# A change to a kernel

A Trainium2 kernel in raw Bass. Each change is traced through the code before it is run; then its result is given, and at the end why.

## The inputs

From the reference program:

~~~python
D_MODEL = 1024
BATCH = 1
SEQ = 1024
DEPTH = 2
GRID_W = 64
CTX_LEN = 256
EPS = 1e-6
F_GROUPS = 4
F_GDIM = 64
F_WIDTH = F_GROUPS * F_GDIM
NA_HEADS = 8
HEAD_DIM = 64
NA_WIDTH = NA_HEADS * HEAD_DIM
NA_WIN_R = 8
NA_WIN_C = 16
ATTN_SCALE = HEAD_DIM ** -0.5
ROPE_BASE = 10000.0
ROPE_HALF = HEAD_DIM // 2
ROPE_PER_AXIS = HEAD_DIM // 4
CONV_WIDTH = 256
CONV_K = 3
N_BRANCH = 3
COL_F = 0
COL_Q = COL_F + F_WIDTH
COL_K = COL_Q + NA_WIDTH
COL_V = COL_K + NA_WIDTH
COL_CX = COL_V + NA_WIDTH
COL_CB = COL_CX + CONV_WIDTH
COL_CC = COL_CB + CONV_WIDTH
COL_G = COL_CC + CONV_WIDTH
IN_WIDTH = COL_G + N_BRANCH * D_MODEL
N_EXPERTS = 16
N_GROUPS = 4
EXPERTS_PER_GROUP = N_EXPERTS // N_GROUPS
TOPK_GROUPS = 1
TOP_K = 2
D_EXPERT = 512
MOE_BLOCK = 128
kernel_name = 'hybrid_fourier_na_conv_grouped_moe_dit'
_drawn_inputs = setup_inputs
def setup_inputs(seed: int = 0) -> dict:
    key = jax.random.key(seed)
    ks = jax.random.split(key, 24)
    D = D_MODEL
    def nrm(k, shape, scale):
        return jax.random.normal(k, shape, jnp.float32) * scale
    return {
        'x': nrm(ks[0], (BATCH, SEQ, D), 1.0),
        'c': nrm(ks[1], (BATCH, D), 1.0),
        'ctx': nrm(ks[2], (BATCH, CTX_LEN, D), 1.0),
        'c_ctx': nrm(ks[3], (D,), 1.0),
        'ada_w': nrm(ks[4], (DEPTH, D, 6 * D), 0.5 * D ** -0.5),
        'ada_b': nrm(ks[5], (DEPTH, 6 * D), 0.02),
        'norm1_g': 1.0 + nrm(ks[6], (DEPTH, D), 0.05),
        'w_in': nrm(ks[7], (DEPTH, D, IN_WIDTH), D ** -0.5),
        'qn_g': 1.0 + nrm(ks[8], (DEPTH, HEAD_DIM), 0.05),
        'kn_g': 1.0 + nrm(ks[9], (DEPTH, HEAD_DIM), 0.05),
        'rpb': nrm(ks[10], (DEPTH, NA_HEADS, 2 * NA_WIN_R - 1, 2 * NA_WIN_C - 1), 0.2),
        'conv_w': nrm(ks[11], (DEPTH, CONV_K, CONV_WIDTH), CONV_K ** -0.5),
        'w_f': nrm(ks[12], (DEPTH, F_WIDTH, D), F_WIDTH ** -0.5),
        'w_na': nrm(ks[13], (DEPTH, NA_WIDTH, D), NA_WIDTH ** -0.5),
        'w_cv': nrm(ks[14], (DEPTH, CONV_WIDTH, D), CONV_WIDTH ** -0.5),
        'w_o': nrm(ks[15], (DEPTH, D, D), D ** -0.5),
        'norm2_g': 1.0 + nrm(ks[16], (DEPTH, D), 0.05),
        'router_w': nrm(ks[17], (D, N_EXPERTS), D ** -0.5),
        'router_b': nrm(ks[18], (N_EXPERTS,), 0.01),
        'w1': nrm(ks[19], (DEPTH, N_EXPERTS, D, D_EXPERT), D ** -0.5),
        'w3': nrm(ks[20], (DEPTH, N_EXPERTS, D, D_EXPERT), D ** -0.5),
        'w2': nrm(ks[21], (DEPTH, N_EXPERTS, D_EXPERT, D), D_EXPERT ** -0.5),
    }
def setup_inputs(seed=0):
    import zlib
    import numpy as np
    out = dict(_drawn_inputs(seed))
    spreads = {}
    factors = {'qn_g': 5.909, 'kn_g': 5.512, 'rpb': 6.499}
    for name, (base, spread) in spreads.items():
        noise = np.random.default_rng([zlib.crc32(name.encode()), seed]).standard_normal(out[name].shape)
        drawn = base * np.exp(spread * noise) if base else spread * noise
        out[name] = __import__('jax').numpy.asarray(drawn.astype(out[name].dtype))
    for name, factor in factors.items():
        out[name] = (out[name] * factor).astype(out[name].dtype)
    return out
~~~

## The kernel

This version passes the check below. Parts that the changes do not touch are left out, as marked.

~~~python
import concourse.bass as bass
from concourse import mybir
from contextlib import ExitStack
import numpy as np
F32 = mybir.dt.float32
F32R = mybir.dt.float32r
I32 = mybir.dt.int32
ALU = mybir.AluOpType
ACT = mybir.ActivationFunctionType
AX = mybir.AxisListType
P = 128
D = 1024
DEPTH = 2
SEQ = 1024
# ... lines 15 to 18 left out
KD = D // P
NTX = SEQ // P
NT = (SEQ + CTX) // P
TOK = SEQ + CTX
F_WIDTH = 256
HEADS = 8
HD = 64
NAW = HEADS * HD
# ... lines 27 to 31 left out
BLOCK_R, BLOCK_C = 8, 16
# ... lines 33 to 37 left out
KS = (0, 256, 768, 1280, 1792, 2560)
EXP = 16
GROUPS = 4
DE = 512
# ... lines 42 to 47 left out
V_RB = V_QG + DEPTH * 4 * HD
V_TOTAL = V_RB + EXP
C_ID = 0
C_DFT = C_ID + P
# ... lines 52 to 58 stand in the diff
A_ATT = A_H + NT * D
A_FT = A_ATT + 4 * TOK
A_YC = A_FT + 2 * TOK
A_R = A_YC + 2 * TOK
A_U = ARENA - NT * F_WIDTH
A_W13 = A_H
A_QK = A_R + 12288
BIAS_SLOT = 2 * LOCAL + CTX
class Count:
    def __init__(self, sem, base=0):
        self.sem, self.base, self.n = sem, base, 0
# ... lines 70 to 75 left out
def hybrid_backbone(nc, a, out):
    with ExitStack() as es:
# ... lines 78 to 80 left out
        banks = [w[:, 512 * i:512 * i + 512] for w in wide for i in range(2)]
# ... lines 82 to 84 left out
        vec = sb("vec", [P, V_TOTAL])
# ... lines 86 to 89 left out
        silu = sb("silu", [P, KD, 2])
        select = sb("select", [P, 2])
        squares = sb("squares", [P, NT])
        state = dict(
# ... lines 94 to 98 left out
            q_rows=nc.dram_tensor("q_rows", [TOK, NAW], F32).ap(),
            k_rows=nc.dram_tensor("k_rows", [TOK, NAW], F32).ap(),
            x_rows=nc.dram_tensor("x_rows", [TOK, D], F32).ap(),
# ... lines 102 to 110 left out
        def sem(name):
            n = names["used"]
            names["used"] += 1
            assert n < STAGE_SEMS
            return stage_semaphores.enter_context(
                nc.semaphore(f"{name}_{names['stage']}", num=sets[names["stage"] % 2][n]))
# ... lines 117 to 129 left out
        def place(at, *dims, dtype=F32):
            skip = at % 8
            start, n = at - skip, int(np.prod(dims)) + skip
            assert start + n <= ARENA
            if (start, n, dtype) not in placed:
                kind = "part" if dtype == F32R else "place"
                placed[start, n, dtype] = nc.alloc_sbuf_tensor_at(f"{kind}_{start}_{n}", [P, n], dtype,
                                                                  offset=arena_base + 4 * start)
            return shaped(placed[start, n, dtype][:, skip:n], dims)
        def part(at, *dims):
            return place(at, *dims, dtype=F32R)
        state["part"] = part
        state["sem"], state["place"], state["clear_last"] = sem, place, clear_last
# ... lines 143 to 157 left out
PLAN_BEFORE = 97
# ... lines 159 to 175 left out
def apart(eng, passed):
    eng.sem_inc(passed, 1)
class Modulations:
    CH = 12
    def __init__(self, s, first, count, weights, rows, order=None):
        self.s, self.weights, self.rows = s, weights, rows
        self.chunks = order or range(first, first + count)
        sem = s["sem"]
        self.loaded = [sem(f"ada_w_loaded_{i}") for i in range(len(weights))]
        self.product, self.copied = sem("mod_product"), sem("mod_rows_copied")
        self.turned, self.kept = sem("mod_turned"), sem("mod_kept")
    def load(self, eng, i):
        layer, chunk = divmod(self.chunks[i], self.CH)
        b = i % len(self.weights)
        if i >= len(self.weights):
            eng.wait_ge(self.product, i - len(self.weights) + 1)
        eng.dma_start(self.weights[b], self.s["a"]["ada_w"][layer, chunk]).then_inc(self.loaded[b], 16)
    def clear_rows(self, dve):
        dve.memset(self.rows, 0.0).then_inc(self.copied, 1)
        dve.wait_ge(self.copied, 1)
    def multiply(self, pe, i):
        b = i % len(self.weights)
        pe.wait_ge(self.loaded[b], 16 * (i // len(self.weights) + 1))
        if i:
            pe.wait_ge(self.copied, 4 * i + 1)
        for h in range(KD // 4):
            for j in range(4):
                mm = pe.matmul(self.s["banks"][6][32 * j:32 * j + 2, :], self.s["silu"][:, 4 * h + j, :],
                               self.weights[b][:, 4 * h + j, :], start=h == 0, stop=h == KD // 4 - 1)
        mm.then_inc(self.product, 1)
    def copy(self, dve, i):
        dve.wait_ge(self.product, i + 1)
        if i:
            dve.wait_ge(self.turned, i)
        for j in range(4):
            dve.tensor_copy(self.rows[32 * j:32 * j + 2], self.s["banks"][6][32 * j:32 * j + 2, :])\
                .then_inc(self.copied, 1)
    def turn(self, pe, i):
        pe.wait_ge(self.copied, 4 * i + 5)
        if i:
            pe.wait_ge(self.kept, i)
        for t in range(4):
            mm = pe.matmul(self.s["banks"][7][:, 2 * t:2 * t + 2], self.rows[:, t * P:(t + 1) * P],
                           self.s["select"][:], start=True, stop=True)
        mm.then_inc(self.turned, 1)
    def keep(self, dve, i):
        layer, chunk = divmod(self.chunks[i], self.CH)
        dve.wait_ge(self.turned, i + 1)
        at = V_ADAB + layer * 48 + 4 * chunk
        dve.tensor_tensor(self.s["mod"][:, layer, 4 * chunk:4 * chunk + 4, :],
                          self.s["banks"][7][:, 0:8].rearrange("p (t w) -> p t w", w=2),
                          self.s["vec"][:, at:at + 4].unsqueeze(2).broadcast_to([P, 4, 2]), ALU.add)\
            .then_inc(self.kept, 1)
FIRST_CHUNKS = 4
# ... lines 230 to 236 stand in the diff
    HI, LO, U = part(A_H, NT, KD, P), part(A_X, NT, KD, P), place(A_U, NT, F_WIDTH)
    X, XN = place(A_H, NT, D), place(A_X, NT, D)
    F, Q, K, V = range(4)
    width = [256, 512, 512, 512]
    raw_at, hi_at = w_rows_at()
    at = A_ATT
# ... lines 243 to 269 stand in the diff
    work = first + second
    N1 = len(first)
    NF = sum(c == F for c, _ in first)
# ... lines 273 to 280 stand in the diff
        sem("v_rows")
# ... lines 282 to 284 left out
    s_sc, s_b, s_bc = sem("scale1_done"), sem("norm_rows"), sem("norm_rows_copied")
# ... lines 286 to 294 stand in the diff
    def load_weights(sp, c):
        w = s["a"]["w_rows"]
        sp.dma_start(raw[c], w[layer, :, KS[c] * KD:KS[c] * KD + width[c] * KD].rearrange("p (k n) -> p k n", k=KD))\
            .then_inc(s_w[c], 16)
    with nc.Block() as block:
        @block.sync
        def _(sp):
            s["clear_last"](sp)
            if layer == 0:
                def load_x(t):
# ... lines 305 to 323 stand in the diff
                    sp.dma_start(X[:, t], s["x_rows"][t * P:(t + 1) * P]).then_inc(s_x[t], 16)
                used = sp.value_load(s["plan"][0:1, PLAN_USED:PLAN_USED + 1], min_val=1, max_val=48)
                sp.wait_ge(s["y_added"], (used + 1) // 2 * 32 + 32)
                apart(sp, s_go)
                for t in range(NT):
                    if t >= 5:
                        sp.wait_ge(s_y[t % 5], 16)
                    sp.dma_start(XN[:, t], s["acc"][t * P:(t + 1) * P]).then_inc(s_y[t % 5], 16)
                sp.dma_start(trig, s["a"]["trig"]).then_inc(s_trig, 16)
# ... lines 333 to 342 left out
            for m, (c, t) in enumerate(second):
                if (c, t) == (K, 1):
                    sp.wait_ge(s_mm, N1 + m - 1)
                    for i in range(4):
                        rows = slice(i % 2 * 4, i % 2 * 4 + 4)
# ... lines 348 to 359 left out
        def _(pe):
            def broadcast(n):
                v, w, h = rows[n]
                if v == 0:
                    pe.wait_ge(s_sc, 2)
                if n >= 4:
                    pe.wait_ge(s_bc, n - 3)
                src = (scale1[:], mod[:, layer, 0:KD, :], mod[:, max(layer - 1, 0), 5 * KD:6 * KD, :])[v]
                broadcast_columns(s, pe, [src[:, 4 * h + j, w:w + 1] for j in range(4)], banks[n % 4]).then_inc(s_b, 1)
            def turn(t):
                pe.wait_ge(s_xn, t + 1)
                if t >= 2:
                    pe.wait_ge(s_lo, 2 * t - 2)
                for h in range(2):
                    for j in range(4):
                        mm = pe.transpose(banks[4 + 2 * (t % 2) + h][:, j * P:(j + 1) * P],
                                          XN[:, t, (4 * h + j) * P:(4 * h + j + 1) * P], s["ident"][:])
                    mm.then_inc(s_turn, 1)
            def product(n):
                c, t = work[n]
                m = n - N1
                if m < 0:
                    bank = n % 4
                    if n >= 4:
# ... lines 384 to 390 stand in the diff
                    bank = (4 + m) % 8
                    if m == 0:
                        pe.wait_ge(s_lo, 2 * NT)
                    elif m == 4:
                        pe.wait_ge(s_free, NF)
                        pe.wait_ge(s_vc, NT)
# ... lines 397 to 420 stand in the diff
            turn(0)
            for t in range(NT):
                if (F, t) in place_of:
                    product(place_of[F, t])
                if t + 1 < NT:
                    turn(t + 1)
                product(place_of[V, t])
            for n in range(N1, len(work)):
                product(n)
# ... lines 430 to 436 stand in the diff
                v, w, h = rows[n]
                act.wait_ge(s_b, n + 1)
                act.activation((gain, shift, g2)[v][w][:, h * 512:(h + 1) * 512], banks[n % 4][:], ACT.Copy)\
                    .then_inc(s_bc, 1)
            def measure(t):
# ... lines 442 to 453 left out
            def copy_turned(t):
                if layer:
                    act.wait_ge(s_xst[t % 4], 16 * (t // 4 + 1))
                for h in range(2):
                    act.wait_ge(s_turn, 2 * t + h + 1)
                    act.activation(HI[:, t, 4 * h:4 * h + 4].rearrange("p a b -> p (a b)"),
                                   banks[4 + 2 * (t % 2) + h][:], ACT.Copy).then_inc(s_hi, 1)
            def copy_f(t):
                n = place_of[F, t]
                act.wait_ge(s_mm, n + 1)
                act.activation(U[:, t], banks[n % 4][:, 0:256], ACT.Copy).then_inc(s_free, 1)
            def copy_v(t):
                n = place_of[V, t]
                act.wait_ge(s_mm, n + 1)
                if t >= 4:
# ... lines 469 to 500 stand in the diff
                copy_turned(t)
# ... lines 502 to 507 stand in the diff
                    for k in range(KD):
                        round_weights(Q, k)
# ... lines 510 to 514 left out
            for m, (c, t) in enumerate(second):
# ... lines 516 to 522 left out
                act.activation(hroot[:, m % 2], ssum[:, m % 2], ACT.Sqrt, bias=s["eps"][:, 0:1],
                               scale=1.0 / HD).then_inc(s_rt, 1)
        @block.vector
        def _(dve):
            def leave_weights(c, k):
                dve.wait_ge(s_whi, split_at[c] + k + 1)
                dve.tensor_tensor(wlo[c][:, k], raw[c][:, k], whi[c][:, k].bitcast(F32), ALU.subtract)\
                    .then_inc(s_wlo, 1)
# ... lines 531 to 552 stand in the diff
                    dve.wait_ge(s_hi, 2 * t + h + 1)
                    at = slice(4 * h, 4 * h + 4)
# ... lines 555 to 559 left out
            def scale_gain():
                gains = vec[:, V_N1 + layer * KD:V_N1 + (layer + 1) * KD]
                dve.tensor_scalar(scale1[:], mod[:, layer, KD:2 * KD, :], 1.0, None, ALU.add).then_inc(s_sc, 1)
                dve.wait_ge(s_sc, 1)
# ... lines 564 to 598 stand in the diff
            dve.wait_ge(s_trig, 16)
            dve.tensor_scalar(gq, vec[:, RQ:RQ + HD], HD ** -0.5, None, ALU.mult).then_inc(s_tab, 1)
            for j in range(4):
                g = vec[:, RQ + j * HD:RQ + (j + 1) * HD].unsqueeze(1).broadcast_to([P, NTX, HD])
                if j < 2:
                    dve.tensor_scalar(tabs[:, j], trig[:, j % 2], HD ** -0.5, None, ALU.mult).then_inc(s_tab, 1)
                    dve.wait_ge(s_tab, 2 + 2 * j)
                    dve.tensor_tensor(tabs[:, j], tabs[:, j], g, ALU.mult).then_inc(s_tab, 1)
                else:
                    dve.tensor_tensor(tabs[:, j], trig[:, j % 2], g, ALU.mult).then_inc(s_tab, 1)
# ... lines 609 to 636 left out
        def _(pool):
# ... lines 638 to 640 left out
            for m, (c, t) in enumerate(second):
# ... lines 642 to 653 left out
                if t < NTX:
                    rots += 2
                    pool.wait_ge(s_rot, rots)
                    pool.tensor_tensor(res[r], res[r], rot[b], ALU.add).then_inc(s_res, 1)
# ... lines 658 to 664 stand in the diff
    nc, sem, place, vec, banks = s["nc"], s["sem"], s["place"], s["vec"], s["banks"]
    part = s["part"]
# ... lines 667 to 673 stand in the diff
    xc = [place(at + UW + i * 512, 512) for i in range(2)]
    y = place(A_R + 4 * KD * W + 4096, TOK)
    spans = [(0, 512, 1), (512, 512, 1)] + ([] if last else [(1024, 256, 3)])
    work = [(j, sp) for j in range(2) for sp in spans]
    ada_at = {}
    if layer == 0:
        ada = Modulations(s, FIRST_CHUNKS, CONV_CHUNKS, [place(A_ATT, KD, 512), place(A_R + 4 * KD * W, KD, 512)],
# ... lines 681 to 683 left out
    s_ahead = sem("cosines_loaded")
    s_whi, s_wlo, s_mm, s_zero = sem("weights_hi"), sem("weights_lo"), sem("conv_product"), sem("conv_zeros")
    s_x, s_g, s_u, s_y = sem("conv_x"), sem("conv_gate"), sem("conv_u"), sem("conv_y")
    NW = len(spans)
    with nc.Block() as block:
# ... lines 689 to 698 left out
        def _(pe):
            turn = None
# ... lines 701 to 780 left out
    nc, sem, place, banks = s["nc"], s["sem"], s["place"], s["banks"]
    U, FT = place(A_U, NT, F_WIDTH), place(A_FT, 2, TOK)
    H = SEQ // 2
    at = A_R
# ... lines 785 to 792 left out
    at = A_R + 16384
# ... lines 794 to 797 left out
    s_small, s_mm, s_ab, s_fm, s_f, s_odd = sem("dft_small_loaded"), sem("dft_product"), sem("dft_copied"), \
        sem("dft_channels"), sem("ft_written"), sem("odd_copied")
    modulate = layer == 0
    if modulate:
        ada = Modulations(s, FIRST_CHUNKS + CONV_CHUNKS, FOURIER_CHUNKS, ada_weights, place(A_ATT + 4096, 512))
# ... lines 803 to 913 left out
    place = s["place"]
    qs, ks = place(A_QK, NT, P), place(A_QK + TOK, NT, P)
    return qs, ks, [place(A_QK + 2 * TOK + i * BIAS_SLOT, BIAS_SLOT) for i in range(3)]
def load_queries_and_keys(s, sp, pair, last, q_loaded, k_loaded):
    qs, ks, _ = attention_inputs(s)
# ... lines 919 to 921 left out
        rows = s["q_rows"][rb * 512:(rb + 1) * 512, cols].rearrange("(r b c) d -> b r c d", r=BLOCK_R, b=4)
# ... lines 923 to 927 left out
    to = attention_inputs(s)[2][(pair * 6 + k) % 3]
# ... lines 929 to 932 left out
    nc, sem, place, banks, wide, ident = s["nc"], s["sem"], s["place"], s["banks"], s["wide"], s["ident"]
    ATT = place(A_ATT, PAIRS, TOK)
    at = A_R
# ... lines 936 to 944 left out
    qs, ks, bias = attention_inputs(s)
    at = A_QK + 2 * TOK + 3 * BIAS_SLOT
# ... lines 947 to 964 left out
    s_zero, s_q, s_k = sem("bias_zeros"), sem("q_loaded"), sem("k_loaded")
    s_v = [sem(f"v_loaded_{b}") for b in range(2)]
    s_bias = [sem(f"bias_loaded_{i}") for i in range(3)]
# ... lines 968 to 972 left out
    s_pv, s_at, s_ahead = sem("weighted"), sem("normalised"), sem("gate_weights_loaded")
# ... lines 974 to 1241 left out
GATE_W_AT = (A_QK, A_R + KD * TOK, A_QK + TOK)
def load_gate_weights(s, sp, layer, chunk, q, loaded):
    at, n = q * KD + sum(BRANCH_KS[:q]), KD + BRANCH_KS[q]
# ... lines 1245 to 1247 left out
    nc, sem, place, banks, part = s["nc"], s["sem"], s["place"], s["banks"], s["part"]
# ... lines 1249 to 1252 left out
    at = A_R + KD * TOK
    wb = [place(GATE_W_AT[q], KD + branches[q][1], P) for q in range(3)]
    wlo = [part(GATE_W_AT[q], KD, P) for q in range(3)]
    whi = [part(at + 4608 + q * 1024, KD, P) for q in range(3)]
# ... lines 1257 to 1265 left out
    s_zero, s_fill = sem("zeros"), sem("slots_filled")
# ... lines 1267 to 1317 left out
            def round_weights(i, q):
                act.wait_ge(s_w[q], i * 16 + 16)
                act.activation(whi[q], wb[q][:, 0:KD], ACT.Copy).then_inc(s_whi, 1)
# ... lines 1321 to 1332 left out
            def leave_weights(i, q):
                dve.wait_ge(s_whi, i * 3 + (q + 1))
                dve.tensor_tensor(wlo[q], wb[q][:, 0:KD], whi[q].bitcast(F32), ALU.subtract).then_inc(s_wlo, 1)
# ... lines 1336 to 1372 left out
        mm = pe.matmul(bank[:, j * P:(j + 1) * P], col.broadcast_to([P, P]), s["ident"][:], start=True, stop=True)
    return mm
def mix_and_route(s, layer, last):
    nc, sem, place, vec, mod, banks, part = (s[k] for k in ("nc", "sem", "place", "vec", "mod", "banks", "part"))
# ... lines 1377 to 1379 left out
    at = A_R + KD * TOK
    wo = [place(A_ATT, KD, 512), place(at, KD, 512)]
    wlo = [part(A_ATT, KD, 512), part(at, KD, 512)]
    whi = [part(A_ATT + 4096, KD, 512), part(at + 4096, KD, 512)]
    g1 = place(A_ATT + 8192, 2, D)
    X, H2 = [place(i * D, D) for i in range(3)], [place((3 + i) * D, D) for i in range(3)]
    mul, add = place(6 * D, 2, D), place(8 * D, 2, D)
    HT2 = [place(A_H + t * D, KD, P) for t in range(NQ)]
    junk = [place(A_H + t * D, D) for t in range(NQ)]
    at = A_R + KD * TOK + 8192
# ... lines 1390 to 1400 left out
        at, size = free[0], int(np.prod(dims))
# ... lines 1402 to 1406 left out
    hi, both, top, mark = cell(8, 2), cell(8, 2), cell(8), cell(8)
# ... lines 1408 to 1410 left out
    nb, acc, nbr, cmp, cols, before = cell(8), cell(EXP), cell(EXP), cell(EXP), cell(8), cell(EXP)
# ... lines 1412 to 1417 left out
    s_b, s_bc, s_sh, s_mul, s_one = sem("mod_rows"), sem("mod_rows_copied"), sem("scale2"), sem("scale2_gain"), \
        sem("ones")
    s_mm, s_t, s_x = sem("out_product"), sem("gated_out"), sem("x_updated")
    s_sq, s_rt, s_r, s_a, s_h2 = sem("squares2"), sem("root2"), sem("rstd2"), sem("rows_scaled2"), sem("h2_ready")
# ... lines 1422 to 1427 left out
    s_sent, s_zero, s_w1 = s["pool_dma_sem"]("tokens_sent"), sem("no_tokens_before"), sem("w1_loaded")
# ... lines 1429 to 1473 left out
            def broadcast(n):
                v, w, h = broadcasts[n]
                if v == 1:
                    pe.wait_ge(s_sh, 1)
                if n >= 4:
                    pe.wait_ge(s_bc, n - 3)
                src = (mod[:, layer, 2 * KD:3 * KD, :], sc2, mod[:, layer, CB:CB + KD, :])[v]
                broadcast_columns(s, pe, [src[:, 4 * h + j, w:w + 1] for j in range(4)], banks[4 + n % 4])\
                    .then_inc(s_b, 1)
# ... lines 1483 to 1494 left out
            def turn(t):
                pe.wait_ge(s_h2, t + 1)
                if t == 0:
                    pe.wait_ge(s_bc, len(broadcasts))
                else:
                    pe.wait_ge(s_tc, 2 * t)
                for h in range(2):
                    for j in range(4):
                        mm = pe.transpose(banks[4 + h][:, j * P:(j + 1) * P],
                                          H2[t % 3][:, (4 * h + j) * P:(4 * h + j + 1) * P], s["ident"][:])
                    mm.then_inc(s_tn, 1)
# ... lines 1506 to 1561 left out
            def round_weights(h, k):
                if h and k % 4 == 0:
                    act.wait_ge(s_w[k // 4], 16)
                act.activation(whi[h][:, k], wo[h][:, k], ACT.Copy).then_inc(s_whi, 1)
# ... lines 1566 to 1578 left out
            def norm(t):
                act.wait_ge(s_x, updated(t))
                act.activation(junk[t], X[t % 3], ACT.Square, accum_out=sq[:, t:t + 1]).then_inc(s_sq, 1)
                act.wait_ge(s_sq, t + 1)
                act.activation(root[:, t:t + 1], sq[:, t:t + 1], ACT.Sqrt, bias=s["eps"][:, 0:1], scale=1.0 / D)\
                    .then_inc(s_rt, 1)
            def copy_rows(n):
                v, w, h = broadcasts[n]
                act.wait_ge(s_b, n + 1)
                act.activation((g1, mul, add)[v][:, w, h * 512:(h + 1) * 512], banks[4 + n % 4][:], ACT.Copy)\
                    .then_inc(s_bc, 1)
# ... lines 1590 to 1614 left out
            def leave_weights(h, k):
                dve.wait_ge(s_whi, h * KD + k + 1)
                dve.tensor_tensor(wlo[h][:, k], wo[h][:, k], whi[h][:, k].bitcast(F32), ALU.subtract)\
                    .then_inc(s_wlo, 1)
            def update(t, h):
                n, cs = order(t, h), slice(h * 512, (h + 1) * 512)
                dve.wait_ge(s_mm, n + 1)
                if n >= 2:
                    dve.wait_ge(s_x, n - 1)
                dve.tensor_tensor(tmp[n % 2], banks[n % 4][:], g1[:, t // NTX, cs], ALU.mult).then_inc(s_t, 1)
                if h == 0:
                    dve.wait_ge(s_xl[t % 3], 16 * (t // 3 + 1))
                dve.wait_ge(s_t, n + 1)
                dve.tensor_tensor(X[t % 3][:, cs], X[t % 3][:, cs], tmp[n % 2], ALU.add).then_inc(s_x, 1)
            def norm(t):
                w = t // NTX
                dve.wait_ge(s_rt, t + 1)
                dve.reciprocal(rstd[:, t:t + 1], root[:, t:t + 1]).then_inc(s_r, 1)
                dve.wait_ge(s_r, t + 1)
                if t >= 3:
                    dve.wait_ge(s_hst[t % 3], 16 * (t // 3))
                    dve.wait_ge(s_tn, 2 * (t - 2))
                dve.scalar_tensor_tensor(H2[t % 3], X[t % 3], rstd[:, t:t + 1], mul[:, w], ALU.mult, ALU.mult)\
                    .then_inc(s_a, 1)
                dve.wait_ge(s_a, t + 1)
                dve.tensor_tensor(H2[t % 3], H2[t % 3], add[:, w], ALU.add).then_inc(s_h2, 1)
# ... lines 1641 to 1777 left out
def experts(s, layer, last):
    nc, sem, place, banks, part = s["nc"], s["sem"], s["place"], s["banks"], s["part"]
    MAXB = ((SEQ if last else TOK) * 2 + EXP * (P - 1)) // P
    ROUNDS = (MAXB + 1) // 2
    w13 = place(A_W13, 2, 2 * KD, DE)
    wlo, whi = part(A_W13, 2, 2 * KD, DE), part(A_W13 + 16384, 2, 2 * KD, DE)
    w2 = place(A_W13 + 32768, 2, DE // P, D)
    at = 0
# ... lines 1786 to 1798 left out
    s_w2 = [sem("w2_loaded_even"), sem("w2_loaded_odd")]
# ... lines 1800 to 1806 stand in the diff
    s_tx, s_xh, s_xl, s_h1, s_h3, s_sl, s_g = sem("slots_turned"), sem("slots_hi"), sem("slots_lo"), \
        sem("w1_product"), sem("w3_product"), sem("silu"), sem("gated")
    s_tg, s_gc, s_3c, s_done = sem("gated_turned"), sem("gated_copied"), sem("w3_product_copied"), sem("stores_done")
    s_y, s_yc, s_sp = sem("w2_product"), sem("y_copied"), sem("loads_passed")
# ... lines 1811 to 1819 left out
    with nc.Block() as block:
        @block.sync
        def _(sp):
# ... lines 1823 to 1825 left out
            for e in range(EXP):
# ... lines 1827 to 1843 left out
                if e >= 2:
                    sp.wait_ge(s_w2[b], 16 * (e // 2 + 1))
                    sp.wait_ge(s_y, before * 2 + 2)
                    apart(sp, s_sp)
                sp.dma_start(w2[:, b], s["a"]["w2"][layer, e]).then_inc(s_w2[b], 16)
            done = sp.value_load(plan[0:1, PLAN_BEFORE + EXP:PLAN_BEFORE + EXP + 1], min_val=0, max_val=MAXB + 2)
            for s_product in (s_h1, s_h3):
# ... lines 1851 to 1863 stand in the diff
                sp.wait_ge(s_w2[b], 16 * (EXP // 2 + 1))
        @block.tensor
        def _(pe):
            pe.sem_inc(s_h1, 1)
            pe.sem_inc(s_h3, 1)
            pe.sem_inc(s_y, 2)
# ... lines 1870 to 1988 left out
        def _(dve):
            dve.sem_inc(s_split, 2 * PIECES)
            with dve.Fori(0, EXP - 1, 2) as e:
                for b in range(2):
                    for i in range(PIECES):
                        at = slice(i * PK, (i + 1) * PK)
                        dve.wait_ge(s_w13[b][i], e * 8 + 16)
                        dve.tensor_copy(whi[:, b, at], w13[:, b, at]).then_inc(s_whi, 1)
                        dve.wait_ge(s_whi, e * PIECES + (b * PIECES + i + 1))
# ... lines 1998 to 2003 stand in the diff
            def leave_turned(half, b, n):
                pool.wait_ge(s_xh, n * 4 + (2 * half + 6))
                at = slice(4 * half, 4 * half + 4)
                pool.tensor_tensor(xlo[b][:, at], xraw[b][:, at], xhi[b][:, at].bitcast(F32), ALU.subtract)\
                    .then_inc(s_xl, 1)
            def gate(n):
                pool.wait_ge(s_sl, n + 2)
                pool.wait_ge(s_3c, n + 2)
                pool.tensor_tensor(gl, h3, sl, ALU.mult).then_inc(s_g, 1)
# ... lines 2013 to 2050 left out
def combine(s, layer, last):
    nc, sem, place, mod, banks = s["nc"], s["sem"], s["place"], s["mod"], s["banks"]
    X, Y = place(A_H, NT, D), place(A_X, NT, D)
    g2 = place(A_H + NT * D, D)
    s_y = [sem(f"y_rows_{t}") for t in range(NTX)]
    s_b, s_g, s_t3, s_x, s_out, s_go = sem("g2_rows"), sem("g2_copied"), sem("gated_by_g2"), sem("x_done"), \
        sem("out_stored"), sem("adds_passed")
    with nc.Block() as block:
# ... lines 2059 to 2077 left out
        def _(sp):
# ... lines 2079 to 2087 left out
            sp.wait_ge(s_out, 16 * NTX)
def _constants():
# ... lines 2090 to 2099 left out
    d = np.stack([np.cos(angle), np.sin(angle)]).reshape(2, 2, P, CTX).transpose(2, 1, 0, 3)
# ... lines 2101 to 2106 stand in the diff
                          (t % GRID_W).astype(np.float32)[:, None] * inv], 1).astype(np.float32)
# ... lines 2108 to 2113 left out
def _routing():
# ... lines 2115 to 2122 left out
    rows = np.zeros((P, NT, 2, 2), np.int32)
    rows[..., 0] = (np.arange(P)[:, None] + P * np.arange(NT))[:, :, None]
# ... lines 2125 to 2141 left out
def kernel(**inputs):
    import concourse.bacc as bacc
    from concourse.bass_utils import run_bass_kernel_spmd as run
    def arr(name):
        return np.asarray(inputs[name])
    def columns(v):
        return v.reshape(-1, P).T
    vectors = np.zeros((P, V_TOTAL), np.float32)
    vectors[:, V_C:V_C + 2 * KD:2] = columns(arr("c")[0])
    vectors[:, V_C + 1:V_C + 2 * KD:2] = columns(arr("c_ctx"))
    for layer in range(DEPTH):
# ... lines 2153 to 2163 left out
    consts, trig, dft = _constants()
    routing, info_rows, info_empty = _routing()
    w_in = arr("w_in").reshape(DEPTH, KD, P, -1).transpose(0, 2, 1, 3)
    rows = [w_in[:, :, :, a:b].reshape(DEPTH, P, -1) for a, b in zip(KS[:4], KS[1:5])]
# ... lines 2168 to 2177 left out
    data = dict(
        x=arr("x"), ctx=arr("ctx"), vectors=vectors, consts=consts, routing=routing, info_rows=info_rows, info_empty=info_empty, trig=trig, dft=dft,
        ada_w=arr("ada_w").reshape(DEPTH, KD, P, 12, 512).transpose(0, 3, 2, 1, 4),
# ... lines 2181 to 2186 stand in the diff
    )
    nc = bacc.Bacc("TRN2", target_bir_lowering=False, num_devices=1)
# ... lines 2189 to 2196 left out
~~~

## The check

Each version is built for the chip and then run in the instruction-level simulator with its race detector on. The run must end, and the outputs must be finite and agree with the reference within bounds. A version can fail by a data race, a semaphore race, a deadlock, NaN or inf, wrong values, a read of memory that it has not written, or a refusal by the build. The simulator fills memory that was never written with NaN and refuses most reads of bytes that still belong to an earlier tile.

## Change 1, to the kernel above

~~~diff
--- before.py
+++ after.py
@@ -52,7 +52,8 @@
 C_DCTX = C_DFT + 4 * P
 C_SEL = C_DCTX + 4 * CTX
 C_ALT = C_SEL + 2
-C_TOTAL = C_ALT + 2
+C_PICK = C_ALT + 2
+C_TOTAL = C_PICK + 4 * P
 ARENA = 51904
 A_X = 0
 A_H = A_X + NT * D
@@ -230,7 +231,7 @@
 CONV_CHUNKS = 16
 FOURIER_CHUNKS = 2 * Modulations.CH - FIRST_CHUNKS - CONV_CHUNKS
 def w_rows_at():
-    base = (6144, 12288, 0, 8192), (0, 16384, 4096, 2048)
+    base = (6144, 14336, 6144, 8192), (12288, 18432, 10240, 22528)
     return [[A_ATT + at for at in part] for part in base]
 def arrive_and_project(s, layer, last):
     nc, sem, place, part, vec, mod, banks = (s[k] for k in ("nc", "sem", "place", "part", "vec", "mod", "banks"))
@@ -243,27 +244,27 @@
     raw = [place(raw_at[c], KD, width[c]) for c in range(4)]
     wlo = [part(raw_at[c], KD, width[c]) for c in range(4)]
     whi = [part(hi_at[c], KD, width[c]) for c in range(4)]
-    split_at = {F: 0, V: KD, Q: 2 * KD, K: 3 * KD}
-    at += 20480
-    res = [place(at + i * 512, 512) for i in range(4)]
-    ada_rows = place(at, 512)
-    at += 2048
+    split_at = {F: 0, V: KD, Q: 2 * KD, K: 3 * KD} if layer == 0 else {Q: 0, K: KD}
     trig = place(at, 2, NTX, HD)
     tabs = place(at + 1024, 4, NTX, HD)
-    gq = place(at + 3072, HD)
-    at += 3136
+    pick, gain1 = place(at + 1024, 4, P), place(at + 1536, D)
+    at += 3072
     rows_of = [[place(at + v * D, D) for v in range(3)], [place(hi_at[Q] + v * D, D) for v in range(3)]]
     gain, shift, g2 = ([rows_of[w][v] for w in range(2)] for v in range(3))
     junk = place(at + 2 * D, D)
     sqb = [place(at + i * 512, 512) for i in range(2)]
     xr = [place(at + 1024 + i * 512, 512) for i in range(2)]
     rot = [place(at + 2048 + i * 512, 512) for i in range(2)]
-    at += 3072
+    at = A_ATT + 26624
+    res = [place(at + i * 512, 512) for i in range(4)]
+    partial = place(at, 4, 512)
+    at += 2048
+    gq = place(at + 80, HD)
     ssum = place(at, 2, HEADS)
     hroot = place(at + 16, 2, HEADS)
     rinv = place(at + 32, 2, HEADS)
     root, rstd = place(at + 48, NT), place(at + 64, NT)
-    assert at + 80 <= A_U
+    assert at + 80 + HD <= A_U
     sq, scale1 = s["squares"], s["scale1"]
     first = [(c, t) for t in range(NT) for c in (F, V) if c == V or not last or t < NTX]
     second = [(Q, t) for t in range(NTX if last else NT)] + [(K, t) for t in range(NT)]
@@ -273,8 +274,11 @@
     place_of = {item: n for n, item in enumerate(work)}
     rows = [(v, w, h) for v in ([] if layer == 0 else [2]) + [0, 1] for w in range(2) for h in range(2)]
     NR = len(rows)
-    def row_copies(v, w):
-        return rows.index((v, w, 1)) + 1
+    def wait_rows(eng, v, w, halves=2):
+        if layer == 0:
+            eng.wait_ge((s_gain, s_bc)[v], 2 * w + halves)
+        else:
+            eng.wait_ge(s_bc, rows.index((v, w, 1)) + 1)
     s_w = [sem(f"w_in_{'FQKV'[c]}_loaded") for c in range(4)]
     s_x, s_st = {t: sem(f"x_loaded_{t}") for t in range(NTX if layer else 0, NT)}, [sem(f"stored_{i}") for i in range(4)]
     s_trig, s_tab, s_mm, s_free, s_vc = sem("trig_loaded"), sem("tables"), sem("row_product"), sem("f_rows"), \
@@ -286,9 +290,11 @@
     s_x2, s_xroot, s_rstd, s_a, s_xn = sem("x_squared"), sem("x_root"), sem("x_rstd"), sem("x_scaled"), sem("x_normed")
     s_turn, s_hi, s_lo, s_ahead = sem("turned"), sem("hi"), sem("lo"), sem("conv_weights_loaded")
     if layer == 0:
-        weights = [place(raw_at[Q], KD, 512), place(hi_at[Q], KD, 512), place(A_X, KD, 512), place(A_X + 4096, KD, 512)]
-        ada = Modulations(s, 0, FIRST_CHUNKS, weights, ada_rows, (2, 3, 0, 1))
+        weights = [place(a, KD, 512) for a in (raw_at[Q], hi_at[Q], hi_at[V], A_X + 4 * D)]
+        s_ada = [sem(f"ada_w_loaded_{i}") for i in range(FIRST_CHUNKS)]
         s_vec, s_small, s_silu, s_eps = sem("vectors_loaded"), sem("small_loaded"), sem("silu_done"), sem("eps_set")
+        s_zero, s_bias, s_prod, s_part, s_part2, s_gain = sem("partials_cleared"), sem("ada_bias_loaded"), \
+            sem("mod_product"), sem("partials_copied"), sem("partials_copied_too"), sem("gain_rows")
     else:
         s_y, s_go = [sem(f"y_loaded_{t}") for t in range(5)], sem("adds_passed")
         s_gy, s_up, s_xst = sem("gated_by_g2"), sem("x_updated"), [sem(f"x_stored_{i}") for i in range(4)]
@@ -305,19 +311,22 @@
                     rows = s["a"]["x"][0][t * P:(t + 1) * P] if t < NTX else \
                         s["a"]["ctx"][0][(t - NTX) * P:(t - NTX + 1) * P]
                     sp.dma_start(X[:, t], rows).then_inc(s_x[t], 16)
-                ada.load(sp, 0)
-                ada.load(sp, 1)
+                def load_ada(i):
+                    sp.dma_start(weights[i], s["a"]["ada_w"][0, (2, 3, 0, 1)[i]]).then_inc(s_ada[i], 16)
+                sp.dma_start(vec[:], s["a"]["vectors"]).then_inc(s_vec, 16)
+                load_ada(0)
+                load_ada(1)
                 load_x(0)
-                ada.load(sp, 2)
-                ada.load(sp, 3)
+                load_ada(2)
+                load_ada(3)
                 load_weights(sp, F)
                 load_x(1)
                 load_weights(sp, V)
                 for t in range(2, NT):
                     load_x(t)
-                    if t == 4:
+                    if t == 6:
                         sp.dma_start(trig, s["a"]["trig"]).then_inc(s_trig, 16)
-                sp.wait_ge(ada.product, FIRST_CHUNKS)
+                sp.wait_ge(s_prod, FIRST_CHUNKS)
                 load_weights(sp, Q)
             else:
                 for t in range(NTX, NT):
@@ -384,7 +393,8 @@
                         was = work[n - 4][0]
                         pe.wait_ge(s_free if was == F else s_vc, sum(k == was for k, _ in work[:n - 3]))
                     else:
-                        pe.wait_ge(s_bc, NR)
+                        wait_rows(pe, 0, 1)
+                        wait_rows(pe, 1, 1)
                     if c == F or last and t >= NTX:
                         pe.wait_ge(s_lo, 2 * t + 2)
                 else:
@@ -397,24 +407,41 @@
                     elif m >= 8:
                         pe.wait_ge(s_xr, m - 7)
                 for k in range(KD):
-                    if t == 0:
+                    if t == 0 and c in split_at:
                         pe.wait_ge(s_whi, split_at[c] + k + 1)
                         pe.wait_ge(s_wlo, split_at[c] + k + 1)
                     mm = split_product(pe, banks[bank][:, 0:width[c]], (HI[:, t, k, :], LO[:, t, k, :]),
                                        (whi[c][:, k], wlo[c][:, k]), k == 0, k == KD - 1)
                 mm.then_inc(s_mm, 1)
+            def modulate(i):
+                pe.wait_ge(s_ada[i], 16)
+                for k in range(KD):
+                    for j in range(4):
+                        if k % 4 == j:
+                            mm = pe.matmul(banks[4 + i][32 * j:32 * j + 2, :], s["silu"][:, k, :], weights[i][:, k, :],
+                                           start=k < 4, stop=k >= 4)
+                mm.then_inc(s_prod, 1)
+            def pick_rows(n):
+                v, w, h = rows[n]
+                i = 2 * v + h
+                pe.wait_ge(s_part, 2 * i + 2)
+                pe.wait_ge(s_part2, 2 * i + 2)
+                if v:
+                    pe.wait_ge(s_gain, n - 3)
+                pe.matmul(banks[n % 4][:], pick[:, 2 * v + w], partial[:, i], start=True, stop=True).then_inc(s_b, 1)
             if layer == 0:
                 pe.wait_ge(s_silu, 1)
-                pe.wait_ge(s_small, 32)
-                for i in range(FIRST_CHUNKS):
-                    ada.multiply(pe, i)
-                    ada.turn(pe, i)
-                    if i == 1:
-                        for n in range(4):
-                            broadcast(n)
-                pe.wait_ge(ada.kept, FIRST_CHUNKS)
-            for n in range(NR if layer else 4, NR):
-                broadcast(n)
+                modulate(0)
+                modulate(1)
+                pe.wait_ge(s_small, 48)
+                pe.wait_ge(s_bias, 48)
+                for n in range(4):
+                    pick_rows(n)
+                modulate(2)
+                pick_rows(4)
+                modulate(3)
+                for n in range(5, NR):
+                    pick_rows(n)
             if layer:
                 for n in range(NR):
                     broadcast(n)
@@ -430,7 +457,7 @@
         @block.scalar
         def _(act):
             def round_weights(c, k):
-                if k == 0 and (layer == 0 or c in (Q, K)):
+                if k == 0:
                     act.wait_ge(s_w[c], 16)
                 act.activation(whi[c][:, k], raw[c][:, k], ACT.Copy).then_inc(s_whi, 1)
             def copy_rows(n):
@@ -469,32 +496,41 @@
                     act.wait_ge(s_st[t % 4], 16 * (t // 4))
                 act.activation(res[t % 4], banks[n % 4][:], ACT.Copy).then_inc(s_vc, 1)
             if layer == 0:
-                act.dma_start(vec[:], s["a"]["vectors"]).then_inc(s_vec, 16)
+                def copy_partials(i):
+                    act.wait_ge(s_prod, i + 1)
+                    for j in (2, 3):
+                        act.activation(partial[32 * j:32 * j + 2, i], banks[4 + i][32 * j:32 * j + 2, :], ACT.Copy)\
+                            .then_inc(s_part2, 1)
                 act.dma_start(s["ident"][:], s["a"]["consts"][:, C_ID:C_ID + P]).then_inc(s_small, 16)
-                act.dma_start(s["select"][:], s["a"]["consts"][:, C_SEL:C_SEL + 2]).then_inc(s_small, 16)
+                act.dma_start(pick, s["a"]["consts"][:, C_PICK:C_PICK + 4 * P].rearrange("p (a b) -> p a b", b=P))\
+                    .then_inc(s_small, 16)
+                act.dma_start(gain1, s["a"]["norm1_rows"]).then_inc(s_small, 16)
+                act.dma_start(s["select"][:], s["a"]["consts"][:, C_SEL:C_SEL + 2]).then_inc(s_bias, 16)
+                act.wait_ge(s_zero, 2)
+                act.dma_start(partial[2:3, 0:2], s["a"]["ada_b"][0:1, 2 * 512:4 * 512]
+                              .rearrange("o (c n) -> o c n", n=512)).then_inc(s_bias, 16)
+                act.dma_start(partial[2:3, 2:4], s["a"]["ada_b"][0:1, 0:2 * 512]
+                              .rearrange("o (c n) -> o c n", n=512)).then_inc(s_bias, 16)
                 act.wait_ge(s_vec, 16)
                 act.activation(s["silu"][:], vec[:, V_C:V_C + 2 * KD].rearrange("p (k w) -> p k w", w=2),
                                ACT.Silu).then_inc(s_silu, 1)
                 act.wait_ge(s_eps, 1)
+                copy_partials(0)
+                copy_partials(1)
                 measure(0)
-                for n in range(6):
-                    copy_rows(n)
+                copy_partials(2)
+                copy_rows(4)
+                copy_partials(3)
+                copy_rows(5)
                 for k in range(KD):
                     round_weights(F, k)
-                for n in range(6, NR):
-                    copy_rows(n)
+                copy_rows(6)
+                copy_rows(7)
                 measure(1)
             else:
-                for n in range(4):
-                    copy_rows(n)
-                for k in range(KD):
-                    round_weights(F, k)
-                for k in range(KD):
-                    round_weights(V, k)
-                for n in range(4, NR):
+                for n in range(NR):
                     copy_rows(n)
                 measure(0)
-                measure(1)
             for t in range(NT):
                 if t and (F, t - 1) in place_of:
                     copy_f(t - 1)
@@ -502,6 +538,8 @@
                 if layer == 0 and t == 0:
                     for k in range(KD):
                         round_weights(V, k)
+                if layer and t == 0:
+                    measure(1)
                 if t + 2 < NT:
                     measure(t + 2)
                 if t == NT - 1:
@@ -531,22 +569,25 @@
             def update(t):
                 dve.wait_ge(s_y[t % 5], 16 * (t // 5 + 1))
                 if t == 0:
-                    dve.wait_ge(s_bc, row_copies(2, 1))
+                    wait_rows(dve, 2, 1)
                 dve.tensor_tensor(XN[:, t], XN[:, t], g2[t // NTX], ALU.mult).then_inc(s_gy, 1)
                 if t >= NTX:
                     dve.wait_ge(s_x[t], 16)
                 dve.wait_ge(s_gy, t + 1)
                 dve.tensor_tensor(X[:, t], X[:, t], XN[:, t], ALU.add).then_inc(s_up, 1)
-            def norm(t):
+            def scale(t):
                 w = t // NTX
                 dve.wait_ge(s_xroot, t + 1)
                 dve.reciprocal(rstd[:, t:t + 1], root[:, t:t + 1]).then_inc(s_rstd, 1)
                 dve.wait_ge(s_rstd, t + 1)
-                dve.wait_ge(s_bc, row_copies(0, w))
+                wait_rows(dve, 0, w)
                 dve.scalar_tensor_tensor(XN[:, t], X[:, t], rstd[:, t:t + 1], gain[w], ALU.mult, ALU.mult)\
                     .then_inc(s_a, 1)
+            def norm(t):
+                w = t // NTX
+                scale(t)
                 dve.wait_ge(s_a, t + 1)
-                dve.wait_ge(s_bc, row_copies(1, w))
+                wait_rows(dve, 1, w)
                 dve.tensor_tensor(XN[:, t], XN[:, t], shift[w], ALU.add).then_inc(s_xn, 1)
             def leave_turned(t):
                 for h in range(2):
@@ -564,35 +605,49 @@
                 dve.tensor_tensor(scale1[:], scale1[:], gains.unsqueeze(2).broadcast_to([P, KD, 2]),
                                   ALU.mult).then_inc(s_sc, 1)
             if layer == 0:
+                def copy_partials(i):
+                    dve.wait_ge(s_prod, i + 1)
+                    for j in (0, 1):
+                        dve.tensor_copy(partial[32 * j:32 * j + 2, i], banks[4 + i][32 * j:32 * j + 2, :])\
+                            .then_inc(s_part, 1)
+                dve.memset(partial, 0.0).then_inc(s_zero, 1)
+                dve.wait_ge(s_zero, 1)
+                dve.memset(partial[0:4], 1.0).then_inc(s_zero, 1)
                 dve.memset(s["eps"][:], EPS).then_inc(s_eps, 1)
-                ada.clear_rows(dve)
-                dve.wait_ge(s_vec, 16)
-                for i in range(FIRST_CHUNKS):
-                    ada.copy(dve, i)
-                    ada.keep(dve, i)
-                    if i == 1:
-                        dve.wait_ge(ada.kept, 2)
-                        scale_gain()
-                norm(0)
+                dve.wait_ge(s_zero, 2)
+                copy_partials(0)
+                copy_partials(1)
+                dve.wait_ge(s_small, 48)
+                for n in range(4):
+                    _, w, h = rows[n]
+                    dve.wait_ge(s_b, n + 1)
+                    cs = slice(h * 512, (h + 1) * 512)
+                    dve.tensor_tensor(gain[w][:, cs], banks[n][:], gain1[:, cs], ALU.mult).then_inc(s_gain, 1)
+                scale(0)
+                copy_partials(2)
+                copy_partials(3)
+                dve.wait_ge(s_a, 1)
+                wait_rows(dve, 1, 0)
+                dve.tensor_tensor(XN[:, 0], XN[:, 0], shift[0], ALU.add).then_inc(s_xn, 1)
                 for k in range(KD):
                     leave_weights(F, k)
             else:
                 scale_gain()
-                for c in (F, V):
-                    for k in range(KD):
-                        leave_weights(c, k)
                 update(0)
+                norm(0)
                 update(1)
-                norm(0)
             for t in range(NT):
-                if layer and t + 2 < NT:
+                if layer and 0 < t < NT - 2:
                     update(t + 2)
                 leave_turned(t)
+                if layer and t == 0:
+                    update(2)
                 if t + 1 < NT:
                     norm(t + 1)
                 if layer == 0 and t == 0:
                     for k in range(KD):
                         leave_weights(V, k)
+            dve.wait_ge(s_trig, 16)
             for k in range(KD):
                 leave_weights(Q, k)
             RQ = V_QG + layer * 4 * HD
@@ -658,7 +713,7 @@
                 else:
                     pool.sem_inc(s_res, 1)
 def conv_weights(s):
-    return s["place"](A_R, 2, KD, 3 * P)
+    return s["place"](A_R + 6 * KD * P, 2, KD, 3 * P)
 def cosines(s):
     return s["place"](A_ATT, NTX, SEQ // 2)
 def conv_branch(s, layer, last):
@@ -667,7 +722,7 @@
     HI, LO, YC = part(A_H, NT, KD, P), part(A_X, NT, KD, P), place(A_YC, 2, TOK)
     W = 3 * P
     wb = conv_weights(s)
-    wlo, whi = part(A_R, 2, KD, W), part(A_R + 2 * KD * W, 2, KD, W)
+    whi, wlo = part(A_R, 2, KD, W), part(A_R + 2 * KD * W, 2, KD, W)
     at = A_ATT + 4096 + 512
     UW = TOK + 4
     u = place(at, UW)
@@ -1800,7 +1855,8 @@
     s_whi, s_split = sem("w13_hi"), sem("w13_split")
     s_xb = [s["pool_dma_sem"](f"slots_loaded_{q}") for q in range(2)]
     s_add = s["y_added"] = s["pool_dma_sem"]("y_added")
-    s_ahead, s_free = sem("next_stage_loaded"), sem("even_slot_passed")
+    s_ahead, s_free = [sem(f"next_{name}_loaded") for name in ("x", "f", "v")], sem("even_slot_passed")
+    s_nhi, s_nlo = sem("next_hi"), sem("next_lo")
     s_ig, s_is = ([sem(f"{name}_{q}") for q in range(2)] for name in ("tokens_to_load", "tokens_to_add"))
     togather, toadd = s["togather"], s["toadd"]
     weight = [t[:].bitcast(F32)[:, 1:2] for t in toadd]
@@ -1851,13 +1907,13 @@
                 sp.wait_ge(s_product, done + 1)
                 apart(sp, s_free)
             sp.dma_start(place(A_H, NT, D)[:, 0:NTX], s["x_rows"][0:SEQ].rearrange("(t p) d -> p t d", p=P))\
-                .then_inc(s_ahead, 16)
+                .then_inc(s_ahead[0], 16)
             if not last:
-                for c, n in ((0, F_WIDTH), (3, NAW)):
+                for i, (c, n) in enumerate(((0, F_WIDTH), (3, NAW))):
                     sp.dma_start(place(w_rows_at()[0][c], KD, n),
                                  s["a"]["w_rows"][layer + 1, :, KS[c] * KD:KS[c] * KD + n * KD]
-                                 .rearrange("p (k n) -> p k n", k=KD)).then_inc(s_ahead, 16)
-            sp.wait_ge(s_ahead, 16 if last else 48)
+                                 .rearrange("p (k n) -> p k n", k=KD)).then_inc(s_ahead[1 + i], 16)
+            sp.wait_ge(s_ahead[0], 16)
             for b in range(2):
                 for i in range(PIECES):
                     sp.wait_ge(s_w13[b][i], 16 * (EXP // 2))
@@ -1998,6 +2054,16 @@
                         dve.tensor_tensor(wlo[:, b, at], w13[:, b, at], whi[:, b, at].bitcast(F32), ALU.subtract)\
                             .then_inc(s_split, 1)
             dve.wait_ge(s_split, (EXP + 2) * PIECES)
+            if not last:
+                raw_at, hi_at = w_rows_at()
+                pieces = [(0, F_WIDTH, slice(0, KD))] + [(3, NAW, slice(k, k + 4)) for k in (0, 4)]
+                for i, (c, n, ks) in enumerate(pieces):
+                    raw, hi, lo = place(raw_at[c], KD, n), part(hi_at[c], KD, n), part(raw_at[c], KD, n)
+                    dve.wait_ge(s_ahead[min(i, 1) + 1], 16)
+                    dve.tensor_copy(hi[:, ks], raw[:, ks]).then_inc(s_nhi, 1)
+                    dve.wait_ge(s_nhi, i + 1)
+                    dve.tensor_tensor(lo[:, ks], raw[:, ks], hi[:, ks].bitcast(F32), ALU.subtract).then_inc(s_nlo, 1)
+                dve.wait_ge(s_nlo, len(pieces))
         @block.gpsimd
         def _(pool):
             pool.sem_inc(s_g, 1)
@@ -2101,6 +2167,9 @@
     c[:, C_DCTX:C_DCTX + 4 * CTX] = d.reshape(P, 4 * CTX)
     c[:, C_SEL:C_SEL + 2] = np.arange(P)[:, None] % 32 == np.arange(2)
     c[:, C_ALT:C_ALT + 2] = 1 - 2 * (np.arange(P)[:, None] % 2)
+    for v in range(2):
+        for w in range(2):
+            c[[w, 32 + w, 64 + w, 96 + w, 2] + [3] * (1 - v), C_PICK + (2 * v + w) * P:C_PICK + (2 * v + w + 1) * P] = 1
     t = np.arange(SEQ)
     inv = np.power(np.float32(10000.0), -np.arange(HD // 4, dtype=np.float32) / np.float32(HD // 4))
     ang = np.concatenate([(t // GRID_W).astype(np.float32)[:, None] * inv,
@@ -2181,6 +2250,7 @@
         w_rows=np.concatenate(rows, 2), w_conv=w_conv.reshape(DEPTH, P, 2, KD, 3 * P),
         w_gates=np.concatenate(parts, 3), bias=bias,
         w_o=arr("w_o").reshape(DEPTH, KD, P, 2, 512).transpose(0, 3, 2, 1, 4),
+        ada_b=arr("ada_b"), norm1_rows=np.repeat(arr("norm1_g")[0:1], P, 0),
         norm2_rows=np.repeat(arr("norm2_g")[:, None], P, 1),
         router_w=arr("router_w").reshape(KD, P, EXP).transpose(1, 0, 2),
         w13=w13.reshape(DEPTH, EXP, P, 2 * KD, DE), w2=arr("w2").reshape(DEPTH, EXP, DE // P, P, D).transpose(0, 1, 3, 2, 4),
~~~

### Trace

1. Hunks in order.
- Constants: `C_PICK` adds 4*P columns to consts.
- `w_rows_at`: new raw and hi offsets.
- arrive layout: `trig`, `tabs`, `pick`, `gain1`, `res`, `partial`, `gq` move or appear; `split_at` depends on layer; `wait_rows` replaces `row_copies`.
- Semaphores: `ada` replaced by `s_ada`, `s_zero`, `s_bias`, `s_prod`, `s_part`, `s_part2`, `s_gain`.
- SP: `vec` load moves here; four ada loads carry no wait; Q waits `s_prod`.
- PE: `modulate` into banks 4..7, `pick_rows` into banks 0..3.
- ACT and DVE: partial copies, gain rows, and in layer 1 no F/V split.
- conv: wb moves 6144 words up; whi and wlo swap.
- experts: three `s_ahead` semaphores; DVE splits the next layer's F and V.
- Host: pick matrix, `ada_b`, `norm1_rows`.

2. Layout, in words relative to A_ATT=20480. Raw F is 6144..8192, raw V 8192..12288, hi F 12288..14336, raw Q 14336..18432, hi Q 18432..22528, hi V 22528..26624. Trig is 0..1024, tabs 1024..3072 (pick 1024..1536 and gain1 1536..2560 beneath), rows_of[0] 3072..6144, and res/partial 26624..28672. The small cells end at 28672+144=28816, absolute 49296, against A_U=51904-2560=49344. It fits by 48 words. `rows_of[1]` lies in hi Q at 18432..21504, and raw K (6144..10240) and hi K (10240..14336) cover raw F, raw V and hi F.

3. Is `weights[1]` (hi Q) overwritten by gain[1] while PE reads it? The DVE write waits `s_b` ≥ 3, and PE issues picks after `modulate(1)`; matmuls complete in program order. `weights[2]` (hi V) is overwritten by `round_weights(V)` after `copy_turned(0)`, which follows `turn(0)`, itself after every pick. `weights[3]` is XN tiles 4..7; DVE reaches norm(4) only after `wait_rows(dve, 1, 0)`, so after `s_b` 6, and `pick_rows(5)` follows `modulate(3)`. Raw Q waits `sp.wait_ge(s_prod, FIRST_CHUNKS)`. All four are ordered.

4. Are all bytes of `partial` written? `dve.memset(partial, 0.0)`, then `s_zero` 1, then ones in rows 0..3, then `s_zero` 2. ACT waits `s_zero` 2 before the bias DMAs into row 2; DVE waits 2 before rows 0..1 and 32..33. ACT writes rows 64..65 and 96..97. Row 3 stays 1. PE waits `s_bias` 48 (three DMAs) and `s_part`, `s_part2` at 2i+2. No byte read by the K=128 pick is unwritten.

5. Values. Chunk order (2,3,0,1) puts scale in i=0,1 and shift in i=2,3. The bias slices `2*512:4*512` and `0:2*512` match. The pick columns sum rows w, 32+w, 64+w, 96+w, 2, plus row 3 only for v=0, giving 1+scale or shift. `gain1` then multiplies by norm1_g. For k%4==j each quadrant gets two products: k<4 with start, then k+4 accumulating. The Trainium skill's PSUM page says a first matmul clears one bank × the quadrants it writes, so the four open groups in bank 4+i keep their sums.

6. DVE reads quadrants 0,1 and ACT quadrants 2,3 of bank 4+i at once. Is that a collision? The same page measures different quadrants of one bank as clean. PE moves on to bank 4+i+1. `turn(0)` rewrites banks 4,5 after picks that waited `s_part` and `s_part2` up to 8, so both readers are done there.

7. Banks 0..3: pick 4 overwrites bank 0 after `s_gain` ≥ 1, pick 7 overwrites bank 3 after `s_gain` ≥ 4. Product 0 waits `s_gain` ≥ 4 and `s_bc` ≥ 4 (`2*1+2`). Four `copy_rows` (4..7) supply that 4.

8. Deadlock walk, layer 0. ACT copies partials 0 and 1, then measure(0). PE picks 0..3 need `s_part` and `s_part2` 4, then modulate(2). DVE makes four gains, then scale(0) on `s_xroot` 1, already supplied by measure(0), then partial 2. PE pick 4 needs 6 and 6: both come. modulate(3), partial 3 on both, pick 5; ACT `copy_rows(5)` makes `s_bc` 2 and DVE adds shift. No cycle appears.

9. Layer 1 walk. Updates run 0, 1, then 2 after `leave_turned(0)`, then 3..9 for t=1..7. ACT's measure(1) follows `copy_turned(0)`; measure(2) needs `update(2)`, which needs only `s_hi` from that same `copy_turned(0)`. norm(1) needs measure(1), whose `update(1)` is earlier. It advances. The lines inside `measure` are left out.

10. Is mod[:,0,0:2*KD] still read, now that nothing writes it in layer 0? `broadcast` is called only under `if layer:`, with layer 1's chunks and layer 0's 5*KD columns; `scale_gain` likewise only in the else branch. Printed mix code starts its layer columns at 2*KD. `select` is still loaded, counted in `s_bias`.

11. Tabs overwrite pick and gain1 late on DVE, after `leave_turned` waits that descend from PE's picks. `trig` is elsewhere, and the extra `s_trig` wait repeats a later one; SP issues that DMA without depending on DVE. Res over partial: `copy_v(0)` waits `s_mm`, behind all picks.

12. Ahead load of conv weights: A_R+6144 is relative 16384..22528, over raw Q's tail and hi Q. SP waits `s_mm` ≥ N1+m-1 at (K,1), which is every Q product. K's buffers end at 14336. In conv, wlo at A_R+2*KD*W = A_R+6144 is wb's place and whi lies below, so the in-place subtraction matches. The K load's wait is left out; the old raw K also lay over F/V operands.

13. Experts: w13 spans 10240..26624, whi 26624..43008, w2 43008..51200. Raw F 26624, raw V 28672 and hi F 32768 are within whi; SP loads raw only after `s_h1` and `s_h3` reach done+1. But hi V is 43008..47104, exactly w2 slot 0, and the printed SP waits do not cover the last `s_y`. Could expert 14's w2 product still read it? DVE waits `s_ahead[2]`, which follows the h products that `done + 1` counts. If `done` counts expert 15's h products too and PE finishes expert 14's w2 products before them, in-order matmul completion orders them. That PE loop is left out; slot 1, the last expert's, is not touched. With 1280 tokens × 2 over 16 experts, about 160 slots each, expert 15 is very unlikely to be empty. This remains the thinnest spot, with no printed line breaking it.

14. The DVE split itself: each hi copy is followed by `s_nhi` i+1 before the subtraction, `s_ahead` index 1 for F and 2 for both V halves, and `s_nlo` 3 ends the queue. SP's dropped wait on those DMAs is replaced by DVE's. Layer 1 then skips F/V `s_whi` waits, and `split_at` {Q:0, K:8} matches its counts.

15. Semaphores: arrive gains two in layer 0, experts four; the STAGE_SEMS value is left out. New compute operands are legal: one PSUM input per DVE instruction, 32-aligned partition starts.

16. No printed fault was found. The riskiest new access is DVE's hi V write over w2 slot 0, resting on `sp.wait_ge(s_product, done + 1)` ahead of `s_ahead[2]`. A data race there is the leading alternative; the forecast is a pass.

Verdict before the run: it passes the check (chance of passing: 77 in 100).

### Result

The version read memory that it had not written, or went out of bounds.

~~~text
RuntimeError: Attempt to read data for sbuf tensor place_43008_8192_9705 (id: 180) accessed memory that's potentially conflicting with
  - part_43008_4096_65 (line 137, 
~~~

## Trying a fix

Step 13 located this fault but judged it improbable: `place_43008_8192` is `w2`, and `part_43008_4096` is the next layer's hi V over slot 0. The message is cut after `line 137`, the allocation in `place`. The next layer's weight loads should also wait for the `s_y` of slot 0's products.

~~~diff
--- before.py
+++ after.py
@@ -1910,4 +1910,6 @@
                 .then_inc(s_ahead[0], 16)
             if not last:
+                sp.wait_ge(s_y, done * 2 + 2)
+                apart(sp, s_sp)
                 for i, (c, n) in enumerate(((0, F_WIDTH), (3, NAW))):
                     sp.dma_start(place(w_rows_at()[0][c], KD, n),
~~~

DVE writes hi V only after `s_ahead[2]`, and that load now follows slot 0's w2 products, so no read of `w2` slot 0 can come later. The count follows the printed `before * 2 + 2` and the starting `pe.sem_inc(s_y, 2)`. Risks are a left-out extra use of `s_sp`, whose added increment comes last on SP, and a second fault in layer 1 hidden until now. A pass is likely. Chance of passing: 80 in 100.

The patched version passed the check.

The pass confirms that ending slot 0's last w2 products before the early loads removes the refused read; the patched version was not run on a chip. The patch cures the fault. It gives up the overlap of those products with the raw F and V loads and the F split, which lie below word 43008 and needed no such wait; only DVE's write of hi V needed it. Which w2 product read late was not shown. The PE loop that holds the w2 products and raises `s_y` is left out, so the two counts per block are inferred from the printed `before * 2 + 2`.

## Why change 1 failed

The rule, from the message and the check as described above, is that most reads under the old tensor are refused while the bytes belong to another one, so the writer has to wait for the old tensor's last reader. Before the change the early loads ended below word 43008, over `whi`, and the waits for `s_h1` and `s_h3` released those bytes. The w2 products run later on gated results.

The Trainium skill's architecture page says that engines synchronise only through semaphores, so a chip could multiply by V's weights instead of w2's (not run).

The trace in hindsight. Step 13 had the right place and noted that "the printed SP waits do not cover the last `s_y`". It then let the access go on the assumption that PE finishes expert 14's w2 products before expert 15's h products, and on an average of 160 slots each. Neither is an ordering line: in-order matmul completion helps only if that issue order holds, and an average says nothing of one expert's count.

Step 16 rested the pass on `sp.wait_ge(s_product, done + 1)`, which counts only `s_h1` and `s_h3`.

The printed code showed the missing condition. Before refilling `w2[:, b]`, SP does `sp.wait_ge(s_y, before * 2 + 2)`, so the kernel itself takes `s_y` as the release of a slot. The patched version asks the same of the early loads, with `done` for `before`. Step 16 also named a data race as the leading alternative, whereas the run ended on the overlap check on reads.

To carry over. When a change writes the next stage's data over a buffer still in use, find the semaphore that counts that buffer's own last readers and require that the write be ordered behind those reads, by a wait on it or on something that follows it; a wait on an earlier product in the same pipeline does not by itself release the buffer.
